# A change to a kernel

A Trainium2 kernel in Tile. Each change is traced through the code before it is run; then its result is given, and at the end why.

## The inputs

From the reference program:

~~~python
D_MODEL = 1024
BATCH = 1
SEQ = 128
DEPTH = 1
DEC_BATCH = 1
DEC_SEQ = 1024
PAST_LEN = 128
GRID_W = 64
N_HEADS_A = 8
DK_A = 64
DV_A = 2 * DK_A
E_A = N_HEADS_A * DV_A
N_HEADS_R = 8
DK_R = 64
DV_R = 2 * DK_R
E_R = N_HEADS_R * DV_R
CHUNK = 128
Q_BLOCK = 128
ROPE_BASE = 10000.0
QA_W = N_HEADS_A * 2 * DK_A
KA_W = N_HEADS_A * 2 * DK_A
VA_W = E_A
ZA_W = E_A
QR_W = N_HEADS_R * DK_R
KR_W = N_HEADS_R * DK_R
VR_W = E_R
ZR_W = E_R
IN_W = QA_W + KA_W + VA_W + ZA_W + QR_W + KR_W + VR_W + ZR_W
IN_SPLITS = (QA_W, QA_W + KA_W, QA_W + KA_W + VA_W, QA_W + KA_W + VA_W + ZA_W,
             QA_W + KA_W + VA_W + ZA_W + QR_W, QA_W + KA_W + VA_W + ZA_W + QR_W + KR_W,
             QA_W + KA_W + VA_W + ZA_W + QR_W + KR_W + VR_W)
DEEPNORM_ALPHA = (2.0 * DEPTH) ** 0.25
DEEPNORM_BETA = (8.0 * DEPTH) ** -0.25
MOD_EPS = 1e-6
LN_EPS = 1e-5
kernel_name = "diff_retention_adaln_prefix_step"
F32 = jnp.float32
_first_inputs = setup_inputs
~~~

The reference program's inputs, by name, type and shape:

~~~text
x_prompt: float32 [1, 128, 1024]
x_sample: float32 [1, 1024, 1024]
cache_attn_k: float32 [1, 1, 128, 8, 128]
cache_attn_v: float32 [1, 1, 128, 8, 128]
state_ret_fwd: float32 [1, 1, 8, 64, 128]
state_ret_bwd: float32 [1, 1, 8, 64, 128]
c: float32 [1, 1024]
c_ctx: float32 [1024]
w_mod: float32 [1, 1024, 3072]
b_mod: float32 [1, 3072]
w_in: float32 [1, 1024, 7168]
lam_params: float32 [1, 4, 64]
subln_g: float32 [1, 128]
ret_decay: float32 [1, 2, 8]
ret_gn_g: float32 [1, 1024]
w_pa: float32 [1, 1024, 1024]
w_pr: float32 [1, 1024, 1024]
w_gate: float32 [1, 1024, 2048]
b_gate: float32 [1, 2048]
w_out: float32 [1, 1024, 1024]
ln_g: float32 [1, 1024]
ln_b: float32 [1, 1024]
~~~

## The kernel

This version passes the check below. Parts that the changes do not touch are left out, as marked.

~~~python
import heapq
import math
from contextlib import ExitStack
import numpy as np
import concourse.bass as bass
import concourse.tile as tile
from concourse import mybir
from concourse._compat import with_exitstack
F32 = mybir.dt.float32
F32R = mybir.dt.float32r
AF = mybir.ActivationFunctionType
ALU = mybir.AluOpType
AX = mybir.AxisListType
PSUM = bass.MemoryType.PSUM
P = 128
D = 1024
KT = D // P
NL = 1024
NT = NL + P
NTILE = NT // P
NH = 8
CW = 384
# ... lines 23 to 31 left out
class Sched:
    LAG = 0.2
    def __init__(self):
        self.t = 0.0
        self.e = {"act": 0.0, "dve": 0.0, "pool": 0.0}
        self.held = {"dve": [], "pool": []}
# ... lines 38 to 41 left out
        self.ready = {}
    def op(self, eng, cost, after=None, port=False):
        s = max(self.e[eng], self.t + self.LAG if after is None else after)
        if port:
            other = "pool" if eng == "dve" else "dve"
            mine, theirs = self.held[eng], self.held[other]
# ... lines 48 to 50 left out
            mine.append((s, s + cost))
# ... lines 52 to 55 left out
        self.e[eng] = s + cost
        return self.e[eng] + self.LAG
    def later(self, at, fn, tag=None):
# ... lines 59 to 61 left out
        if tag is not None:
            self.pend.setdefault(tag, []).append(h)
    @staticmethod
    def call(h):
        if h:
            h.pop()()
    def guard(self, tag, bufs):
        h = self.pend.get(tag, [])
        while len(h) >= bufs:
            self.call(h.pop(0))
# ... lines 72 to 80 left out
    def bank(self, tag):
        tok = [None]
        self.banks.setdefault(tag, []).append(tok)
# ... lines 84 to 92 left out
    def run(self, streams, until):
        live = self.live = list(streams)
        while not until():
            self.due()
            nxt = [self.q[0][0]] if self.q else []
            for g in live:
                r = self.ready.get(g, 0.0)
# ... lines 100 to 102 left out
                if r <= self.t:
                    try:
                        self.ready[g] = next(g)
# ... lines 106 to 108 left out
                nxt.append(r)
# ... lines 110 to 113 left out
def hybrid_step(ctx: ExitStack, tc: tile.TileContext, I: dict, O: dict):
# ... lines 115 to 124 left out
    def act(out, in_, func=AF.Copy, after=None, **kw):
        nc.scalar.activation(out, in_, func, **kw)
        extra = sum(not isinstance(v, (int, float)) for v in kw.values())
        return sch.op("act", 0.06 + out.free_size() / 1200 + 0.09 * extra, after)
    def in_sbuf(*aps):
        return all(a.tensor.space != PSUM for a in aps)
    def v_tt(out, a, b, op, after=None):
        nc.vector.tensor_tensor(out, a, b, op=op)
        return sch.op("dve", 0.07 + out.free_size() / 960, after, in_sbuf(a, b))
    def v_ts(out, a, s1, s2, op0, op1=None, after=None, fast=False):
        kw = {} if op1 is None else {"op1": op1}
        nc.vector.tensor_scalar(out, a, s1, s2, op0=op0, **kw)
        return sch.op("dve", 0.12 + out.free_size() / (1920 if fast else 960), after, in_sbuf(out, a))
    def v_stt(out, a, s, b, op0, op1, after=None, **kw):
        nc.vector.scalar_tensor_tensor(out, a, s, b, op0=op0, op1=op1, **kw)
        return sch.op("dve", 0.12 + a.free_size() / 960, after, in_sbuf(a, b))
    def v_recip(out, a, after=None):
        nc.vector.reciprocal(out, a)
        return sch.op("dve", 0.07 + out.free_size() * 0.00625, after)
    def v_bn(out, a, after=None):
        nc.vector.bn_stats(out, a)
        return sch.op("dve", 0.07 + a.free_size() / 960, after)
    def p_tt(out, a, b, op, after=None):
        nc.gpsimd.tensor_tensor(out, a, b, op=op)
        return sch.op("pool", 0.2 + out.free_size() * (0.17 if op == ALU.pow else 0.00205), after, True)
    def p_ts(out, a, s1, op0, after=None):
        nc.gpsimd.tensor_scalar(out, a, s1, None, op0=op0)
        return sch.op("pool", 0.2 + out.free_size() * 0.0013, after, True)
    def hi_of(out, src, after=None):
        return act(out, src, after=after)
    def lo_of(eng, out, src, hi, after=None):
        return (v_tt if eng == "v" else p_tt)(out, src, hi.bitcast(F32), ALU.subtract, after)
    def rstd_of(out, var, eps, after=None):
        f = p_ts(out, var, eps, ALU.add, after)
        return p_tt(out, out, mhalf[:, 0:out.free_size()], ALU.pow, f)
    def dma(out, in_):
        nc.sync.dma_start(out=out, in_=in_)
# ... lines 162 to 170 left out
    RSd = tc.dram_tile((NH, NTILE, P), F32, name="RSd")
    gated = tc.dram_tile((16, P), F32, name="gated")
    const = ctx.enter_context(tc.tile_pool(name="const", bufs=1))
    big = ctx.enter_context(tc.tile_pool(name="big", bufs=1))
    wp = ctx.enter_context(tc.tile_pool(name="wp", bufs=2))
    pz = ctx.enter_context(tc.tile_pool(name="pz", bufs=1))
    PS = {}
    def psum_pool(es, tag, bufs):
        pool = es.enter_context(tc.tile_pool(name="ps_" + tag, bufs=bufs, space=PSUM, reuse_waits="tile"))
        PS[tag] = (pool, bufs)
        sch.banks.pop(tag, None)
    def room(tag):
        return sch.room(tag, PS[tag][1])
    def psum(tag, shape=(P, 512)):
        return PS[tag][0].tile(list(shape), F32, tag=tag, name=tag), sch.bank(tag)
    def psum_now(tag):
        t, tok = psum(tag)
        tok[0] = 0.0
        return t
    psum_pool(ctx, "dn", 2)
    Y = big.tile([P, 2, KT, NT], F32R, name="Y")
    ident = const.tile([P, P], F32, name="ident")
    ones = const.tile([P, 2], F32, name="ones")
    mhalf = const.tile([P, 16], F32, name="mhalf")
    bg = const.tile([P, 16], F32, name="bg")
    bm = const.tile([P, 24], F32, name="bm")
    subg = const.tile([P, 1], F32, name="subg")
    gng = const.tile([P, NH], F32, name="gng")
    nlam = const.tile([P, 1], F32, name="nlam")
    class Job:
        def __init__(self, kind, srcs, rhs, evac, gate=None, pool2=None, pre=None, need=None):
            self.kind, self.srcs, self.rhs, self.evac = kind, srcs, rhs, evac
            self.gate, self.pool2, self.pre = gate, pool2, pre
            self.raw, self.hi, self.lo = [], [], []
            self.ready = 0.0
            self.need = need
        def load(self):
            for s in self.srcs:
# ... lines 209 to 223 stand in the diff
        def k_step(self, ps, hi, lo, k, cs):
            mm(ps, hi[0][:, k, :], self.rhs(k)[:, 0, cs], k == 0, False)
            mm(ps, hi[0][:, k, :], self.rhs(k)[:, 1, cs], False, False)
            mm(ps, lo[0][:, k, :], self.rhs(k)[:, 0, cs], False, k == KT - 1)
        def run(self):
            yield self.ready
            hi, lo = self.views()
            if self.kind == "W":
                for c in range(NC):
                    cs = slice(c * CW, (c + 1) * CW)
                    yield room("dn")
                    if self.pre is not None:
                        self.pre(c)
                    ps, tok = psum("dn")
                    for k in range(KT):
                        if self.need is not None and c == 0:
                            yield self.need(k)
                        self.k_step(ps[:, :CW], hi, lo, k, cs)
                        if k < KT - 1:
                            yield 0
                    tok[0] = self.evac(c, ps[:, :CW])
                    yield 0
            else:
                for i in range(NTILE):
                    ts = slice(i * P, (i + 1) * P)
                    yield room("dn")
                    ps, tok = psum("dn")
                    for k in range(KT):
                        h, l = hi[k // 4][:, k % 4, :], lo[k // 4][:, k % 4, :]
# ... lines 253 to 260 left out
    def dense(nxt, mark):
# ... lines 262 to 264 left out
        cur.split("v")
# ... lines 266 to 268 left out
        while cur is not None:
            if ahead is not None:
                ahead.split()
# ... lines 272 to 279 left out
    def y_of(k):
        return Y[:, :, k, :]
    def load_decays(dec, kx, lp):
        rd = I["ret_decay"]
        dma(dec[:, 0:16], rd.rearrange("d h -> (d h)").partition_broadcast(P))
        rp = rd.rearrange("d (q two) -> two d q", two=2)
        for r in range(2):
            dst = dec[r * 64:(r + 1) * 64, 16:24].rearrange("p (d q) -> p d q", d=2)
            dma(dst, rp[r].partition_broadcast(64))
            dma(dec[r * 64:(r + 1) * 64, 24:32], rd[r].partition_broadcast(64))
        dma(kx, I["ret_kexp"])
        dma(lp, I["lam_params"].partition_broadcast(P))
    def phase_h(first, load_decays):
        es = ExitStack()
        p0 = es.enter_context(tc.tile_pool(name="p0", bufs=1, reuse_waits="tile"))
        with es:
            xnT = p0.tile([P, KT, NT], F32, name="xnT")
            cond = p0.tile([P, KT, 2], F32, name="cond")
            sc = p0.tile([P, KT, 2], F32, name="sc")
            sh = p0.tile([P, KT, 2], F32, name="sh")
            m1 = p0.tile([P, KT, 2], F32, name="m1")
            def p0x(name):
                return p0.tile([P, D], F32, tag="xt", name=name, bufs=6)
            xt, wm = [], {}
            def load_x(i):
                if i in (6, 7):
                    t = pz.tile([P, NT], F32, tag="o_sb", name="xt", bufs=2)[:, :D]
                elif i == 8:
                    t = wp.tile([P, 1024], F32, tag="raw", name="raw", bufs=3)
                else:
# ... lines 310 to 333 stand in the diff
            act(sc, cond, AF.Tanh, scale=0.5)
            v_stt(sc, sc, 1.0, cond, ALU.add, ALU.mult)
            v_ts(sc, sc, 0.5, None, ALU.mult)
            nrm = {}
            def stats(i):
                st = p0.tile([P, 2, 6], F32, tag="st", name="st", bufs=2)
                for g in range(2):
                    v_bn(st[:, g, :], xt[i][:, g * 512:(g + 1) * 512])
                mv = p0.tile([P, 2], F32, tag="mv", name="mv", bufs=4)
                nc.vector.bn_aggr(mv, st)
                rs = p0.tile([P, 2], F32, tag="rs", name="rs", bufs=4)
                rstd_of(rs[:, 0:1], mv[:, 1:2], MOD_EPS)
                nrm[i] = (mv, rs)
            scb = []
            def cond_rows(r):
                scb.append(p0.tile([P, D], F32, name=f"scb{r}"))
                for g in range(2):
                    ps = psum_now("a")
# ... lines 352 to 382 stand in the diff
                    v_stt(rs[:, 1:2], mv[:, 0:1], -1.0, rs[:, 0:1], ALU.mult, ALU.mult)
                    act(xt[i], xt[i], AF.Identity, scale=rs[:, 0:1], bias=rs[:, 1:2])
                else:
                    v_ts(xt[i], xt[i], mv[:, 0:1], rs[:, 0:1], ALU.subtract, ALU.mult, fast=True)
            by = "vvavavavv"
            stats(0)
            stats(1)
            normalise(0)
            cond_rows(0)
            cond_rows(1)
            for i in range(NTILE):
                if i + 2 < NTILE:
                    stats(i + 2)
                if i + 1 < NTILE:
                    normalise(i + 1)
                for g in range(2):
                    tp = psum_now("tp")
                    for k in range(4):
                        kk = g * 4 + k
# ... lines 402 to 441 stand in the diff
                hi, lo = vw[n]
                for c in range(NC):
# ... lines 444 to 468 stand in the diff
        return last_parts
    def v_job(p, pool2):
        def evac(i, ps):
            hh = pz.tile([P, CW], F32R, tag="goh", name="vh", bufs=2)[:, :256].rearrange("p (h d) -> p h d", h=2)
            ll = pz.tile([P, CW], F32R, tag="gol", name="vl", bufs=2)[:, :256].rearrange("p (h d) -> p h d", h=2)
            p2 = ps.rearrange("p (h d) -> p h d", h=2)
            f = hi_of(hh, p2)
            f = lo_of("v", ll, p2, hh, f)
            if i == NTILE - 1:
                nv = pz.tile([P, CW], F32, tag="gt", name="nv", bufs=2)[:, :256]
                f = max(f, act(nv, ps))
                dma(O["nv"][:, p * 256:(p + 1) * 256], nv)
                done["v", 2 * p] = done["v", 2 * p + 1] = True
            vd = Vd.rearrange("h p s i d -> p s i h d")
            dma(vd[:, 0, 1 + i, 2 * p:2 * p + 2], hh.bitcast(F32))
            dma(vd[:, 1, 1 + i, 2 * p:2 * p + 2], ll.bitcast(F32))
            return f
        return Job("V", [I["w_va"][p, 0], I["w_va"][p, 1]], y_of, evac, pool2=pool2)
    def phase_a():
        es_ps = ExitStack()
        early = es_ps.enter_context(tc.tile_pool(name="early", bufs=1))
# ... lines 490 to 496 left out
        def r_job(nm, p):
            def evac(c, ps):
                cs = slice(c * CW, (c + 1) * CW)
                if nm == "qr":
                    R[nm, p] = P_A["qz"]
                    for e in range(2):
                        rows = slice(e * 64, (e + 1) * 64)
                        f = act(P_A["qz"][rows, e, cs], ps[rows])
# ... lines 505 to 511 left out
            return Job("W", [I["w_" + nm][p]], y_of, evac,
                       gate=lambda: 0.0 if p == 0 or ("core", 2 * p - 1) in done else None)
        def k_parts(dst, hb, lb):
            for m in range(2):
                r, o = slice(m * 64, m * 64 + 64), slice(64 - m * 64, 128 - m * 64)
                dma(dst(r, m), hb[r])
                dma(dst(o, m), lb[r])
        def qk_job(kind, h):
            k = kind == "k"
            st = {}
            def evac(c, ps):
# ... lines 523 to 539 left out
                f3 = p_tt(rt[:, :n], rt[:, :n], sw[:, :n], ALU.add, max(f2, f3))
                def fin():
                    ca = slice(c * CW, (c + 1) * CW)
                    if k:
                        f = hi_of(hh[:, ca], rt)
                        lo_of("p", ll[:, ca], rt, hh[:, ca], f)
                    else:
                        f = act(hh[:, ca], rt, scale=0.125)
                        v_stt(ll[:, ca], rt, 0.125, hh[:, ca].bitcast(F32), ALU.mult, ALU.subtract, f)
# ... lines 549 to 557 left out
            return Job("W", [I["w_ka" if k else "w_qa"][h]], y_of, evac)
        def load_small():
            dma(bg, I["b_gate"])
            dma(subg, I["subln_g"])
            dma(gng, I["ret_gn_g"])
# ... lines 563 to 565 left out
        first = [r_job("qr", 0), r_job("kr", 0)]
        todo.append(qk_job("k", 0))
        last_parts = phase_h(first, lambda: load_decays(dec, kx, lp))
# ... lines 569 to 582 left out
        def decays():
            dma(RE, I["ret_const"][:, 4:6])
            cst = pa.tile([P, 4, P], F32, tag="inn", name="cst", bufs=2)
            dma(cst, I["ret_const"][:, 0:4])
# ... lines 587 to 591 left out
            nc.vector.tensor_reduce(sm, lpr, axis=AX.X, op=ALU.add)
            yield sch.op("dve", 0.2)
            act(sm, sm, AF.Exp)
            tmp = pa.tile([P, NTILE, P], F32, tag="U", name="tmp")
            y, s, s2, acc, yc, ln, big_y = [tmp[:, n, 0:32] for n in range(7)]
            big_y = big_y.bitcast(mybir.dt.uint32)
            yield act(y, dec, AF.Exp, scale=math.log(2.0))
            v_tt(nlam, sm[:, 1:2], sm[:, 0:1], ALU.subtract)
            v_ts(nlam, nlam, LAM_INIT, None, ALU.subtract)
            v_ts(yc, y, 0.5, None, ALU.min)
            v_ts(s, yc, -1.0, 2.0, ALU.mult, ALU.add)
# ... lines 603 to 606 left out
            for n in (13, 11, 9, 7, 5, 3, 1):
                v_tt(acc, acc, s2, ALU.mult)
                v_ts(acc, acc, 1.0 / n, None, ALU.add)
            v_stt(lg, acc, -2.0, s, ALU.mult, ALU.mult)
            v_ts(big_y, y, 0.5, None, ALU.is_gt)
            v_ts(ln, y, -1.0, 1.0, ALU.mult, ALU.add)
# ... lines 613 to 617 left out
            v_ts(kdec, kdec, 0.125, None, ALU.mult)
            act(g128, lg[:, 24:32], AF.Exp, scale=float(P))
            for h in range(NH):
                ef = pz.tile([P, CW], F32, tag="tz", name="ef", bufs=2)
                eb = pa.tile([P, CW], F32, tag="rt", name="eb", bufs=2)
                act(ef[:, :P], cst[:, 0, :], AF.Exp, scale=lg[:, h:h + 1])
                yield act(eb[:, :P], cst[:, 1, :], AF.Exp, scale=lg[:, 8 + h:9 + h])
                v_tt(ef[:, :P], ef[:, :P], cst[:, 2, :], ALU.mult)
                v_tt(eb[:, :P], eb[:, :P], cst[:, 3, :], ALU.mult)
                v_tt(DT[:, h, :], ef[:, :P], eb[:, :P], ALU.add)
        def cache():
            ts = {}
            for n, nm in enumerate(("ck", "cv")):
                ts[nm] = pa.tile([P, NTILE * P], F32, tag=f"KD{n}", name="cache")
                dma(ts[nm][:, :NH * P], I[nm].rearrange("p h c -> p (h c)"))
            yield sch.t + 8.0
            for nm in ("ck", "cv"):
# ... lines 635 to 637 left out
                f = hi_of(hh.bitcast(F32R), t)
# ... lines 639 to 650 left out
        def vr_job(p):
            def evac(i, ps):
                if i == 0:
                    R["vr", p] = pa.tile([P, NTILE, 256], F32, tag="vr", name="vr")
                f = act(R["vr", p][:, i, :], ps)
                if i == NTILE - 1:
                    done["vr", p] = f
                return f
            return Job("V", [I["w_vr"][p, 0], I["w_vr"][p, 1]], y_of, evac, pool2=pw2)
# ... lines 660 to 662 left out
        def load_s0(h):
            if h < NH:
                S0[h] = pa.tile([P, P], F32, tag="s0", name="s0", bufs=2)
                dma(S0[h], I["s0"][h])
        def core():
# ... lines 668 to 670 left out
            for p in range(4):
# ... lines 672 to 674 left out
                for d in range(2):
                    rt_f = act(RT[:, d, :], RE[:, d, :], AF.Exp, scale=lg[:, 16 + d * 4 + p:17 + d * 4 + p])
                KD = [pa.tile([P, NTILE, 2, 64], F32, tag=f"KD{e}", name="KD") for e in range(2)]
                for g0, gn in GR:
# ... lines 679 to 682 left out
                    for e in range(2):
                        for d in range(2):
                            col = d * 8 + 2 * p + e
                            tok[0] = v_ts(KD[e][:, g0:g0 + gn, d, :], tp[:, :gn, e * 64:(e + 1) * 64],
                                          kdec[:, col:col + 1], None, ALU.mult)
                kd_f = tok[0]
                for e in range(2):
                    h = 2 * p + e
                    rows = slice(e * 64, (e + 1) * 64)
                    vs = slice(e * P, (e + 1) * P)
                    QD = pa.tile([P, NL], F32, tag="QD", name="QD")
                    for d in range(2):
                        qd_f = p_tt(QD[d * 64:(d + 1) * 64, :].rearrange("p (c i) -> p c i", i=P),
                                    qr[rows, e, :NL].rearrange("p (c i) -> p c i", i=P),
                                    RT[rows, d:d + 1, :].to_broadcast([64, NCH, P]), ALU.mult, rt_f)
# ... lines 698 to 704 left out
                    for g0, gn in (GR[2], GR[0], GR[1]):
# ... lines 706 to 715 left out
                        else:
                            u_tok.append(tok)
                    s_f = sch.t + 0.35
                    for c in range(NCH - 1):
                        b = NCH - 1 - c
                        fw, bw = (s0[0:64, :], s0[64:128, :]) if c == 0 else (SS[0:64, c, :], SS[64:128, b, :])
                        v_stt(SS[0:64, c + 1, :], fw, g128[0:64, h:h + 1], U[c][0:64], ALU.mult, ALU.add, s_f)
                        s_f = v_stt(SS[64:128, b - 1, :], bw, g128[64:128, h:h + 1], U[b][64:128], ALU.mult, ALU.add)
# ... lines 724 to 726 left out
                    osb = pa.tile([P, NTILE, P], F32, tag="U", name="osb")
                    stt = pa.tile([P, NTILE, 6], F32, tag="stt", name="stt")
                    mv = pa.tile([P, NTILE, 2], F32, tag="mvr", name="mvr")
                    outs, o_tok = {}, []
                    def inner(g0, gn):
# ... lines 732 to 736 left out
                        tok[0] = v_tt(t[:, :gn], ips[:, :gn], DT[:, h:h + 1, :].to_broadcast([P, gn, P]), ALU.mult)
                        return g0, gn, t, tok[0]
                    def outp(g0, gn, t, _):
                        ops, tok = psum("a", (P, 4, P))
                        for i in range(gn):
                            c = g0 + i
                            last = c == NTILE - 1
# ... lines 744 to 751 left out
                        o_tok.append(tok)
                        return f
                    todo = []
                    for g in GR:
                        yield room("a")
                        todo.append(inner(*g))
                        if len(todo) == 2:
                            yield max(todo[0][3], s_f, qd_f)
                            yield room("a")
                            outp(*todo.pop(0))
                    yield todo[0][3]
                    yield room("a")
                    f = outp(*todo.pop(0))
                    rstd = pa.tile([P, NTILE], F32, tag="rstd", name="rstd")
                    f = rstd_of(rstd, mv[:, :, 1], LN_EPS, f)
                    normed = [None]
                    def norm():
                        for c in range(NTILE):
                            normed[0] = v_ts(osb[:, c, :], outs[c], mv[:, c, 0:1], rstd[:, c:c + 1],
# ... lines 771 to 776 left out
                    for g0, gn in GR:
# ... lines 778 to 781 left out
                        tok[0] = act(on[:, g0 * P:(g0 + gn) * P].rearrange("p (c i) -> p c i", i=P), tp[:, :gn],
                                     scale=gng[:, h:h + 1])
# ... lines 784 to 800 left out
        dma(rc, I["rope_c"])
        dma(rsn, I["rope_s"])
# ... lines 803 to 809 left out
    def gate_out(c, ps, o, dst, h):
# ... lines 811 to 816 left out
        f = act(tz, ps, AF.Tanh, scale=0.5)
        if sch.e["dve"] <= f:
            f2 = f3 = v_stt(tz, tz, 1.0, ps, ALU.add, ALU.mult, f)
        else:
            f2, f3 = act(zc, ps), None
        def silu():
            f = f3 or v_stt(tz, tz, 1.0, zc, ALU.add, ALU.mult, f2)
            sch.later(p_tt(tz, tz, o, ALU.mult, f), fin, "tz")
        sch.later(f2, silu, "silu")
        def fin():
            ll = pz.tile([P, CW], F32R, tag="gol", name="gol", bufs=2)
            f = hi_of(hh, tz)
            lo_of("p", ll, tz, hh, f)
            dma(dst[0, h, :, cs], hh.bitcast(F32))
            dma(dst[1, h, :, cs], ll.bitcast(F32))
            if c == NC - 1:
                done["gate_out", h, dst is OAd] = True
        return f2
    def phase_b():
# ... lines 836 to 839 left out
        def load_x(k):
            for s in range(2):
                dma(X[k][:, s, :].bitcast(F32), ORd[s, k])
            done["x", k] = sch.t + 6.0
        def load_k(h):
# ... lines 845 to 848 left out
            else:
                X[h - NH] = t[:, :, :NT]
                if ("gate_out", h - NH, False) in done:
                    load_x(h - NH)
        vseq = [(h, g) for h in range(NH) for g in range(3)]
        def load_v():
            if vseq:
                h, g = vseq.pop(0)
# ... lines 857 to 873 left out
        def softmax_stream():
            n = 0
            yield sch.t + 20.0
            for si, (h, c) in enumerate(seq):
                if c == 0:
                    eps[h] = pb.tile([P, NTILE], F32, tag="eps", name="eps", bufs=3)
# ... lines 880 to 887 left out
                for t in range(2 if lat else 1):
# ... lines 889 to 893 left out
                    def fin(E=E, s=s, w=w, e2=eps[h][:, 2 * c + t:2 * c + t + 1]):
                        r = pb.tile([P, 2], F32, tag="r", name="r", bufs=3)
                        v_recip(r[:, 0:1], s[:, 1:2])
                        v_stt(r[:, 1:2], s[:, 0:1], nlam, r[:, 0:1], ALU.mult, ALU.mult)
# ... lines 898 to 906 left out
                    for m in range(2):
# ... lines 908 to 916 left out
                        def exps(m=m, ps=ps[:, :nb, :kw], tok=tok, f=f, E=E, s=s, nm=nm, fin=fin, nb=nb, kw=kw):
                            tok[0] = act(E[m][:, :nb * kw].rearrange("p (b k) -> p b k", b=nb), ps, AF.Exp, after=f,
                                         bias=nm[:, m:m + 1], accum_out=s[:, m:m + 1])
# ... lines 920 to 924 left out
        def rms(h, o_sb, ms):
            yield lambda: ms[1] if len(ms) == 2 else None
            rs = pb.tile([P, NTILE], F32, tag="rs", name="rs", bufs=2)
            f = v_tt(rs, ms[0], eps[h], ALU.add)
            yield p_tt(rs, rs, mhalf[:, :NTILE], ALU.pow, f)
            yield room("tp")
            tp, tok = psum("tp")
            tpose(tp[0:NTILE, :P], rs)
            rt = pb.tile([NTILE, P], F32, tag="rst", name="rst")
            tok[0] = act(rt, tp[0:NTILE, :P])
            dma(RSd[h], rt)
            rb = []
            for c in range(NC):
                rb.append(pb.tile([P, CW], F32, tag="rec", name="rb", bufs=2))
# ... lines 939 to 948 left out
        def pv_stream():
# ... lines 950 to 953 left out
            for h in range(NH):
                yield lambda: 0.0 if h < 2 or ("gate_out", h - 2, True) in done else None
                o_sb = pz.tile([P, NT], F32, tag="o_sb", name="o_sb", bufs=2)
                ms = [pb.tile([P, NTILE], F32, tag="ms", name="ms", bufs=2)]
                sch.spawn(rms(h, o_sb, ms))
                for c in range(5):
# ... lines 960 to 968 left out
                    tiles = list(range(9)) if lat else [0]
                    groups = [tiles[i:i + 2] for i in range(0, len(tiles), 2)]
                    o = None
                    def pv(g):
                        for kt, hi, lo in g[0]:
                            V, vk = (Vt[h, kt // 3], kt % 3) if lat else (Vt[h, 3], 0)
                            first, last = kt == tiles[0], kt == tiles[-1]
                            mm(o[:, :n], V[:, 0, vk, :], hi, first, False)
                            mm(o[:, :n], V[:, 0, vk, :], lo, False, False)
                            mm(o[:, :n], V[:, 1, vk, :], hi, False, last)
# ... lines 979 to 981 left out
                    for g in groups:
                        yield room("tp")
                        tp, tok = psum("tp", (P, 2, 256))
                        for i, kt in enumerate(g):
                            for q in range(nq):
                                tpose(tp[:, i, q * P:(q + 1) * P], ws[q][:, kt * P:(kt + 1) * P])
                        hi = pb.tile([P, 2, 256], F32R, tag="wTh", name="wTh", bufs=2)
                        lo = pb.tile([P, 2, 256], F32R, tag="wTl", name="wTl", bufs=2)
                        m = len(g)
                        f = hi_of(hi[:, :m, :n], tp[:, :m, :n])
                        def low(lo=lo[:, :m, :n], tp=tp[:, :m, :n], hi=hi[:, :m, :n], f=f, tok=tok):
                            tok[0] = lo_of("v", lo, tp, hi, f)
# ... lines 994 to 1000 left out
                        prev = ([(kt, hi[:, i, :n], lo[:, i, :n]) for i, kt in enumerate(g)], lambda tok=tok: tok[0])
# ... lines 1002 to 1014 left out
                    otok[0] = act(o_sb[:, cs], o[:, :n], scale=subg)
                    def post(sq=sq, c=c, nq=nq, ms=ms, f=otok[0]):
# ... lines 1017 to 1022 left out
                        tok[0] = v_ts(ms[0][:, 2 * c:2 * c + nq], sp[:, 0:2 * nq:2], 1.0, None, ALU.mult)
                        if c == 4:
                            ms.append(tok[0])
# ... lines 1026 to 1028 left out
        def vt_job(h):
            def evac(c, ps):
                t = pz.tile([P, CW], F32, tag="gt", name="vt", bufs=2)
                f = act(t, ps)
                def turn():
# ... lines 1034 to 1040 left out
                    f2 = hi_of(hh, tp[:, :CW])
# ... lines 1042 to 1045 left out
                    def low():
                        tok[0] = lo_of("v", ll, tp[:, :CW], hh, f2)
                        for s, v in enumerate((hh, ll)):
# ... lines 1049 to 1054 left out
            return Job("W", [I["w_vat"][h - LATE_V]], y_of, evac)
        def z_job(h):
            def evac(c, ps):
                return gate_out(c, ps, OS[h][:, c * CW:(c + 1) * CW], OAd, h)
            return Job("W", [I["w_za"][h]], y_of, evac, gate=lambda: done.get(("attn", h)))
        def zr_job(h):
# ... lines 1061 to 1066 left out
            return Job("W", [I["w_zr"][h]], y_of, evac, pre=pre)
        def g_job(j):
            def evac(c, ps):
                t = pz.tile([P, CW], F32, tag="gt", name="gt", bufs=2)
                f = act(t, ps, AF.Tanh, scale=0.5, bias=bg[:, j:j + 1])
                dma(Gd[j, :, c * CW:(c + 1) * CW], t)
                return f
            return Job("W", [I["w_gate"][j]], y_of, evac)
        D_ = {}
        def merge_in(kind, j, c):
            if c == NC:
                j, c = j + 1, 0
            if j == KT:
                kind, j = kind + 1, 0
            if kind == 2 or (kind, j, c) in D_:
# ... lines 1082 to 1084 left out
            dma(g, Gd[8 + j if kind == 0 else j, :, cs])
            if kind == 0:
                D_[kind, j, c] = g
            else:
                m = pz.tile([P, CW], F32, tag="tz", name="tz", bufs=2)
                dma(m, Td[j, :, cs])
                D_[kind, j, c] = g, m
        def pr_job(j):
            def pre(c):
                merge_in(0, j, c)
                if c:
                    dma(Y[:, c - 1, j, :].bitcast(F32), OAd[c - 1, j])
            def evac(c, ps):
                t = D_[0, j, c]
                f = v_stt(t, t, 1.0, ps, ALU.add, ALU.mult)
# ... lines 1100 to 1102 left out
            return Job("W", [I["w_pr"][j]], lambda k: X[k], evac, pre=pre,
                       need=lambda k: lambda: done.get(("x", k)))
        def w_out_load(n):
            if n in (3, 4):
                r = D_["pd"].tile([P, D], F32, tag="y", name="wo", bufs=2)
            else:
                r = wp.tile([P, 1024], F32, tag="raw", name="raw", bufs=3)
            dma(r, I["w_out"][n // 4, n % 4])
            D_["wo", n] = r
        def w_out_split(n):
            g, k2 = divmod(n, 4)
            r3 = D_.pop(("wo", n)).rearrange("p (k c) -> p k c", k=2)
            hs = Y[:, 0, 2 * k2:2 * k2 + 2, g * 512:(g + 1) * 512]
            ls = Y[:, 1, 2 * k2:2 * k2 + 2, g * 512:(g + 1) * 512]
            f = hi_of(hs, r3)
            lo_of("v" if n % 2 else "p", ls, r3, hs, f)
        def pa_job(j):
# ... lines 1120 to 1126 left out
            def evac(c, ps):
                cs = slice(c * CW, (c + 1) * CW)
                tr, tm = D_[1, j, c]
                f = v_stt(tr, tr, 1.0, ps, ALU.add, ALU.mult)
                v_tt(tr, tr, tm, ALU.add)
                f2 = hi_of(X[j][:, 0, cs], tr, sch.e["dve"] + 0.15)
                lo_of("v", X[j][:, 1, cs], tr, X[j][:, 0, cs], f2)
# ... lines 1134 to 1141 left out
            return Job("W", [I["w_pa"][j]], y_of, evac, pre=pre)
        gates = list(range(16))
        zs = list(range(NH))
        zrs = list(range(NH))
        prs = list(range(8))
        pas = list(range(8))
        spare = 2
        late_v = [4, 5, 6, 7]
        def nxt():
            if late_v and len(gates) <= (13,13,11,11,)[-len(late_v)]:
                return vt_job(late_v.pop(0))
            if zs and ("z", zs[0]) in done:
                return z_job(zs.pop(0))
            if len(gates) > 14:
                return g_job(gates.pop(0))
            free = len(gates) - (0 if "B" in done else spare)
            if free > 0 and len(gates) > 2 * len(zrs) + 6:
                return g_job(gates.pop(0))
            if zrs:
                return zr_job(zrs.pop(0))
            if free > 0:
                return g_job(gates.pop(0))
            if zs:
                return z_job(zs.pop(0))
            if gates:
                return g_job(gates.pop(0))
            if prs:
                return pr_job(prs.pop(0))
            if pas:
                return pa_job(pas.pop(0))
# ... lines 1172 to 1174 left out
        kx = es_k.enter_context(tc.tile_pool(name="kx", bufs=1, reuse_waits="tile"))
        es = ExitStack()
        pb = es.enter_context(tc.tile_pool(name="pb", bufs=1, reuse_waits="tile"))
# ... lines 1178 to 1185 left out
        pd = es_d.enter_context(tc.tile_pool(name="pd", bufs=1, reuse_waits="tile"))
# ... lines 1187 to 1191 left out
        def x_loads():
            for k in range(KT):
                if ("x", k) not in done:
                    yield lambda: 0.0 if ("gate_out", k, False) in done else None
                    load_x(k)
                    yield sch.t + 3.6
        def ada_gate():
            yield lambda: 0.0 if ("gate_out", NH - 1, True) in done else None
            yield sch.t + 5.0
            scb = [pz.tile([P, NT], F32, tag="o_sb", name="o_sb", bufs=2) for _ in range(2)]
            junk = pd.tile([P, D], F32, tag="gl", name="junk", bufs=1)
            for r in range(2):
                dma(scb[r][:, :D], I["cond_rows"][r].partition_broadcast(P))
            yield sch.t + 4.0
            for r in range(2):
                f = act(junk, scb[r][:, :D], AF.Tanh, scale=0.5)
                v_stt(scb[r][:, :D], junk, 1.0, scb[r][:, :D], ALU.add, ALU.mult, f)
# ... lines 1209 to 1211 left out
            for j in range(KT + 1):
                if j < KT:
                    ws.append(pd.tile([P, D], F32, tag="y", name="gw", bufs=2))
                    dma(ws[j], I["w_adag"][j])
# ... lines 1216 to 1219 left out
                for r in range(2):
                    v_stt(junk, ws[j], 0.5, scb[r][:, :D], ALU.mult, ALU.mult, accum_out=gc[:, r, j:j + 1])
                    yield sch.t + 2.0
            for r in range(2):
                f = v_tt(gc[:, r, :], gc[:, r, :], bm[:, 16:24], ALU.add)
# ... lines 1225 to 1232 left out
            gl = D_["gl"] = pd.tile([P, D], F32, tag="gl", name="gl", bufs=1)
            dma(gl, gated[0:8].rearrange("t d -> (t d)").partition_broadcast(P))
            for nm in ("ln_g", "ln_b"):
                yield sch.t + 3.0
                t = D_[nm] = pz.tile([P, NT], F32, tag="o_sb", name="o_sb", bufs=2)
                dma(t[:, :D], I[nm].partition_broadcast(P))
        sch.run([x_loads(), ada_gate(), stream], lambda: "D" in done)
# ... lines 1240 to 1242 left out
        lng, lnb = D_["ln_g"][:, :D], D_["ln_b"][:, :D]
        def out_stream():
            T = {}
            WS = [512] * (NTILE - 1) + [256]
            def begin(i):
                sch.guard("y", 2)
                y = pd.tile([P, D], F32, tag="y", name="y", bufs=2)
                xt = wp.tile([P, 1024], F32, tag="raw", name="raw", bufs=3)
                dma(xt, I["x"][i])
                gl = D_["gl"]
                if i == NTILE - 1:
                    gl = wp.tile([P, 1024], F32, tag="raw", name="raw", bufs=3)
                    dma(gl, gated[8:16].rearrange("t d -> (t d)").partition_broadcast(P))
                sm = pz.tile([P, CW], F32R, tag="gol", name="sm", bufs=2).bitcast(F32)
                n = D // WS[i]
                T[i] = y, xt, gl, sm[:, 0:6 * n].rearrange("p (g s) -> p g s", g=n), sm[:, 24:26], sm[:, 26:27], []
            def part(i, c0, w):
                ts, gs = slice(i * P, (i + 1) * P), slice(c0, c0 + w)
                y, xt, gl, st, mv, rs, pcs = T[i]
# ... lines 1262 to 1264 left out
                for k in range(KT):
                    mm(ps, X[k][:, 0, ts], Y[:, 0, k, gs], k == 0, False)
                    mm(ps, X[k][:, 0, ts], Y[:, 1, k, gs], False, False)
                    mm(ps, X[k][:, 1, ts], Y[:, 0, k, gs], False, k == KT - 1)
# ... lines 1269 to 1271 left out
                v_stt(ps, xt[:, gs], ALPHA, ps, ALU.mult, ALU.add)
                n = w // WS[i]
                for q in range(n):
                    f = v_bn(st[:, c0 // WS[i] + q, :], ps[:, q * WS[i]:(q + 1) * WS[i]])
                pcs.append((ps, tok, gs))
                if gs.stop < D:
# ... lines 1278 to 1280 left out
                for ps, tok, gs in pcs:
                    tok[0] = v_stt(y[:, gs], ps, mv[:, 0:1], lng[:, gs], ALU.subtract, ALU.mult)
                def fin():
                    for _, _, gs in pcs:
                        v_stt(y[:, gs], y[:, gs], rs, lnb[:, gs], ALU.mult, ALU.add)
                        dma(O["y"][i, :, gs], y[:, gs])
                sch.later(f, fin, "y")
            order = [(0, 0), (1, 0), (0, 512), (1, 512)] + [(i, g) for i in range(2, NTILE) for g in (0, 512)]
            order = [(i, g, 512) for i, g in order[:-1]] + [(NTILE - 1, 512, 256), (NTILE - 1, 768, 256)]
            for i, g, w in order:
                if g == 0:
                    begin(i)
                yield from part(i, g, w)
# ... lines 1294 to 1299 left out
    with tc.manual_schedule():
        b = phase_b()
        later_jobs = next(b)
        stream = dense(lambda: todo.pop(0) if todo else later_jobs(), "D")
# ... lines 1304 to 1306 left out
def _constants():
    f = np.float32
    n_freq = 16
    inv = (f(ROPE_BASE) ** (-np.arange(n_freq, dtype=f) / f(n_freq))).astype(f)
    n = np.arange(NL)
    ang = np.concatenate([(n // GRID_W).astype(f)[:, None] * inv, (n % GRID_W).astype(f)[:, None] * inv], axis=-1)
    cos, sin = np.cos(ang).astype(f), np.sin(ang).astype(f)
    pair = (np.arange(P) % 64) // 2
    sign = np.where(np.arange(P) % 2 == 0, -1.0, 1.0).astype(f)
    rope_c = np.ascontiguousarray(cos[:, pair].T)
    rope_s = np.ascontiguousarray(sin[:, pair].T * sign[:, None])
    j, i = np.arange(P)[:, None], np.arange(P)[None, :]
    tab = np.zeros((P, 6, P), f)
    tab[:, 0] = np.maximum(i - j, 0)
    tab[:, 1] = np.maximum(j - i, 0)
# ... lines 1322 to 1325 left out
    kexp = np.zeros((P, 16), f)
    kexp[:, :8] = (P - 1 - np.arange(P))[:, None]
    kexp[:, 8:] = np.arange(P)[:, None]
    return {"rope_c": rope_c, "rope_s": rope_s, "ident": np.eye(P, dtype=f), "ret_const": tab, "ret_kexp": kexp}
def _cols(w):
    n = w.shape[1] // P
    return w.reshape(KT, P, n, P).transpose(2, 1, 0, 3).reshape(n, P, KT * P)
def _rows(w, width, per):
    g = w.shape[1] // width
    return w.reshape(KT // per, per, P, g, width).transpose(3, 0, 2, 1, 4).reshape(g, KT // per, P, per * width)
def _col(v):
    return v.reshape(-1, P).T
def _layout(a):
    w_in = a["w_in"][0]
    names = (("qa", 1024), ("ka", 1024), ("va", 1024), ("za", 1024), ("qr", 512), ("kr", 512), ("vr", 1024), ("zr", 1024))
    out, off = {}, 0
    for nm, n in names:
        w = w_in[:, off:off + n]
        off += n
        if nm == "va":
            out["w_vat"] = _cols(w[:, LATE_V * P:])
            w = w[:, :LATE_V * P]
        out["w_" + nm] = _rows(w, 256, 4) if nm in ("va", "vr") else _cols(w)
# ... lines 1349 to 1355 stand in the diff
    out["b_mod"] = _col(a["b_mod"][0])
    out["cond_rows"] = np.stack([a["c"][0], a["c_ctx"]])
    out["ck"] = a["cache_attn_k"][0, 0].transpose(2, 1, 0)
    out["cv"] = a["cache_attn_v"][0, 0]
    out["s0"] = np.concatenate([a["state_ret_fwd"][0, 0], a["state_ret_bwd"][0, 0]], axis=1)
    out["lam_params"] = a["lam_params"][0]
    out["subln_g"] = a["subln_g"][0].reshape(P, 1)
    out["ret_decay"] = a["ret_decay"][0]
    out["ret_gn_g"] = _col(a["ret_gn_g"][0])
    out["w_pa"] = _cols(a["w_pa"][0])
    out["w_pr"] = _cols(a["w_pr"][0])
    out["w_gate"] = _cols(a["w_gate"][0])
    out["b_gate"] = _col(a["b_gate"][0])
    out["w_out"] = _rows(a["w_out"][0], 512, 2)
    out["ln_g"] = a["ln_g"][0]
    out["ln_b"] = a["ln_b"][0]
    out.update(_constants())
    return out
_OUTS = {"y": (NTILE, P, D), "nk": (NH, P, P), "nv": (P, D), "st": (NH, P, P)}
def kernel(**inputs):
    import concourse.bacc as _bacc
# ... lines 1377 to 1381 left out
    for name, a in _layout({k: np.asarray(v) for k, v in inputs.items()}).items():
        a = np.ascontiguousarray(a)
        arrays[f"in_{name}"] = a
        ins[name] = nc.dram_tensor(f"in_{name}", a.shape, _mybir.dt.from_np(a.dtype), kind="ExternalInput").ap()
    for name, shape in _OUTS.items():
        outs[name] = nc.dram_tensor(f"out_{name}", shape, _mybir.dt.float32, kind="ExternalOutput").ap()
# ... lines 1388 to 1390 left out
    y = r["out_y"].reshape(NT, D)
    nk = r["out_nk"].transpose(2, 0, 1).reshape(1, 1, P, NH, P)
    nv = r["out_nv"].reshape(1, 1, P, NH, P)
    st = r["out_st"]
    return (
        np.ascontiguousarray(y[NL:]).reshape(1, P, D),
        np.ascontiguousarray(y[:NL]).reshape(1, NL, D),
        np.ascontiguousarray(nk),
        np.ascontiguousarray(nv),
        np.ascontiguousarray(st[:, :64]).reshape(1, 1, NH, 64, P),
        np.ascontiguousarray(st[:, 64:]).reshape(1, 1, NH, 64, P),
    )
~~~

## The check

Each version is built for the chip and then run in the instruction-level simulator with its race detector on. The run must end, and the outputs must be finite and agree with the reference within bounds. A version can fail by a data race, a semaphore race, a deadlock, NaN or inf, wrong values, a read of memory that it has not written, or a refusal by the build. The simulator fills memory that was never written with NaN and refuses most reads of bytes that still belong to an earlier tile. Tile gives a tile its slot at its first write; tiles of one tag take their slots in the order in which the code first writes them, while other ready work may be reordered; a deadlock over slots is found when the kernel is built.

## Change 1, to the kernel above

~~~diff
--- before.py
+++ after.py
@@ -209,15 +209,16 @@
                 r = wp.tile([P, 1024], F32, tag="raw", name="raw", bufs=3)
                 dma(r, s)
                 self.raw.append(r)
+        def split_hi(self, i=0):
+            self.hi.append((self.pool2 if i else wp).tile([P, 1024], F32R, tag="whi", name="whi"))
+            self.ready = hi_of(self.hi[i], self.raw[i])
+        def split_lo(self, eng="p", i=0):
+            self.lo.append((self.pool2 if i else wp).tile([P, 1024], F32R, tag="wlo", name="wlo"))
+            self.ready = lo_of(eng, self.lo[i], self.raw[i], self.hi[i], self.ready)
         def split(self, eng="p"):
-            for i, r in enumerate(self.raw):
-                pool = self.pool2 if i else wp
-                h = pool.tile([P, 1024], F32R, tag="whi", name="whi")
-                l = pool.tile([P, 1024], F32R, tag="wlo", name="wlo")
-                f = hi_of(h, r)
-                self.ready = lo_of(eng, l, r, h, f)
-                self.hi.append(h)
-                self.lo.append(l)
+            for i in range(len(self.raw)):
+                self.split_hi(i)
+                self.split_lo(eng, i)
         def views(self):
             n = KT if self.kind == "W" else 4
             return [[t.rearrange("p (k c) -> p k c", k=n) for t in x] for x in (self.hi, self.lo)]
@@ -310,24 +311,29 @@
                     t = p0x("xt")
                 dma(t, I["x"][i])
                 xt.append(t)
-            def load_wm(kind, j):
-                t = wm[kind, j] = p0x("wm")
-                dma(t, I["w_" + kind][j])
-            GS = ((2, 4), (4, KT))
+            def load_shift(j):
+                t = wm["shift", j] = p0x("wm")
+                dma(t, I["w_shift"][j])
+            GS = ((0, 4), (0, 2), (2, 6))
             def load_wk(g, k):
                 a, b = GS[g]
                 n = 8 // (b - a)
-                t = p0x("wk") if (g, k) in ((1, 4), (1, 6)) else p0.tile([P, D], F32, tag="wk", name="wk", bufs=3)
+                t = p0x("wk") if k == 6 or g == 1 else p0.tile([P, D], F32, tag="wk", name="wk", bufs=3)
                 t = t.rearrange("p (k c) -> p k c", k=n)
-                dma(t, I["w_scale_k"][k:k + n, :, (a - 2) * P:(b - 2) * P].rearrange("k p c -> p k c"))
+                dma(t, I["w_scale_k" if g else "w_mod01"][k:k + n, :, a * P:b * P].rearrange("k p c -> p k c"))
                 for i in range(n):
                     wm[g, k + i] = t[:, i, :]
+            load_x(0)
             dma(cond, I["cond"])
-            load_x(0)
+            load_x(1)
             dma(ident, I["ident"])
             dma(bm, I["b_mod"])
-            for i in range(1, NTILE):
+            for i in range(2, NTILE):
                 load_x(i)
+                if i in (2, 3, 5):
+                    load_wk(0, {2: 0, 3: 2, 5: 4}[i])
+                if i == 7:
+                    load_wk(0, 6)
             junk = p0.tile([P, D], mybir.dt.bfloat16, name="junk")
             nc.gpsimd.memset(ones, 1.0 / P)
             nc.gpsimd.memset(mhalf, -0.5)
@@ -352,31 +358,30 @@
                     for k in range(4):
                         mm(ps[:, k * P:(k + 1) * P], sc[:, 4 * g + k, r:r + 1].to_broadcast([P, P]), ident, True, True)
                     act(scb[r][:, g * 512:(g + 1) * 512], ps)
-            def by_rows(kind, j):
-                d = m1 if kind == "scale" else sh
+            def by_rows(j):
                 for r in range(2):
-                    v_stt(junk, wm[kind, j], 1.0, scb[r], ALU.mult, ALU.mult, accum_out=d[:, j, r:r + 1])
-                if kind == "scale":
-                    v_ts(d[:, j, :], d[:, j, :], bm[:, 8 + j:9 + j], 1.0, ALU.add, ALU.add)
-                else:
-                    v_ts(d[:, j, :], d[:, j, :], bm[:, j:j + 1], None, ALU.add)
+                    v_stt(junk, wm["shift", j], 1.0, scb[r], ALU.mult, ALU.mult, accum_out=sh[:, j, r:r + 1])
+                v_ts(sh[:, j, :], sh[:, j, :], bm[:, j:j + 1], None, ALU.add)
             scale_ps = {}
             def scale_k(g, k):
                 n = (GS[g][1] - GS[g][0]) * P
                 if k == 0:
-                    scale_ps[g] = psum_now("tp")
+                    scale_ps[g] = psum_now("tp" if g else "dn")
                 mm(scale_ps[g][0:2, :n], sc[:, k, :], wm[g, k], k == 0, k == KT - 1)
             def scale_cols(g):
-                a, b = GS[g]
+                n = GS[g][1] - GS[g][0]
                 rows = p0.tile([2, 512], F32, tag="rows", name="rows")
-                act(rows[:, :(b - a) * P], scale_ps[g][0:2, :(b - a) * P])
+                act(rows[:, :n * P], scale_ps[g][0:2, :n * P])
                 tp = psum_now("tp")
-                for j in range(b - a):
+                for j in range(n):
                     nc.tensor.transpose(tp[:, 2 * j:2 * j + 2], rows[:, j * P:(j + 1) * P], ident[0:2, 0:2])
                     sch.t += 0.107
-                v_stt(m1[:, a:b, :], tp[:, 0:2 * (b - a)].rearrange("p (j r) -> p j r", r=2), 1.0,
-                      bm[:, 8 + a:8 + b].rearrange("p (j o) -> p j o", o=1).to_broadcast([P, b - a, 2]),
-                      ALU.add, ALU.add)
+                for j0, dst, a, m, one in (((0, m1, 0, 2, 1.0), (2, sh, 0, 2, 0.0)), ((0, m1, 2, 2, 1.0),),
+                                           ((0, m1, 4, 4, 1.0),))[g]:
+                    c0 = 8 + a if one else a
+                    v_stt(dst[:, a:a + m, :], tp[:, 2 * j0:2 * (j0 + m)].rearrange("p (j r) -> p j r", r=2), one,
+                          bm[:, c0:c0 + m].rearrange("p (j o) -> p j o", o=1).to_broadcast([P, m, 2]),
+                          ALU.add, ALU.add)
             def normalise(i):
                 mv, rs = nrm.pop(i)
                 if by[i] == "a":
@@ -402,40 +407,44 @@
                         tpose(tp[:, k * P:(k + 1) * P], xt[i][:, kk * P:(kk + 1) * P])
                     act(xnT[:, g * 4:(g + 1) * 4, i * P:(i + 1) * P],
                         tp.rearrange("p (k c) -> p k c", k=4))
+                if i in (2, 4, 5, 7):
+                    for k in range({2: 0, 4: 2, 5: 4, 7: 6}[i], {2: 2, 4: 4, 5: 6, 7: 8}[i]):
+                        scale_k(0, k)
+                if i == 7:
+                    for n in range(2):
+                        first[n].split_hi()
+                    scale_cols(0)
                 if i == 2:
-                    load_wm("scale", 0)
-                    load_wm("shift", 0)
                     first[0].load()
                     first[1].load()
-                    for k in range(0, KT, 4):
-                        load_wk(0, k)
-                    load_wm("scale", 1)
-                    load_wm("shift", 1)
-            first[0].split()
-            first[1].split()
-            for k in range(KT):
-                scale_k(0, k)
-            load_wm("shift", 2)
-            for k in range(0, KT, 2):
-                load_wk(1, k)
-            load_decays()
-            by_rows("scale", 0)
-            by_rows("shift", 0)
-            later_loads = [("shift", j) for j in range(3, KT)]
+                    load_shift(2)
+                    load_wk(1, 0)
+                    load_wk(1, 4)
+                    load_shift(3)
+                    for k in range(0, KT, 2):
+                        load_wk(2, k)
+            for n in range(2):
+                first[n].split_lo("v")
+            later_loads = list(range(4, KT))
             def mod(j):
                 hf = pz.tile([P, NT], F32, tag="o_sb", name="hf", bufs=2)
                 for r, (a, b) in enumerate(((0, NL), (NL, NT))):
-                    act(hf[:, a:b], xnT[:, j, a:b], AF.Identity, scale=m1[:, j, r:r + 1], bias=sh[:, j, r:r + 1])
+                    if j:
+                        act(hf[:, a:b], xnT[:, j, a:b], AF.Identity, scale=m1[:, j, r:r + 1], bias=sh[:, j, r:r + 1])
+                    else:
+                        v_ts(hf[:, a:b], xnT[:, j, a:b], m1[:, j, r:r + 1], sh[:, j, r:r + 1], ALU.mult, ALU.add,
+                             fast=True)
                 hi_of(Y[:, 0, j, :], hf)
-                lo_of("p" if j < KT - 1 else "v", Y[:, 1, j, :], hf, Y[:, 0, j, :])
-                if j + 2 < KT:
-                    by_rows("shift", j + 2)
-                    if later_loads:
-                        load_wm(*later_loads.pop(0))
-            by_rows("scale", 1)
-            by_rows("shift", 1)
+                if j == 0:
+                    by_rows(2)
+                lo_of("v", Y[:, 1, j, :], hf, Y[:, 0, j, :])
+                if 0 < j < KT - 2:
+                    by_rows(j + 2)
+                if later_loads:
+                    load_shift(later_loads.pop(0))
+                    if not later_loads:
+                        load_decays()
             mod(0)
-            scale_cols(0)
             acc = [[psum_now(("dn", "dn", "a", "a", "a", "a")[3 * n + c]) for c in range(NC)] for n in range(2)]
             vw = [j.views() for j in first]
             def k_part(n, k, part):
@@ -444,25 +453,26 @@
                     ps, cs = acc[n][c][:, :CW], slice(c * CW, (c + 1) * CW)
                     if part == 0:
                         mm(ps, hi[0][:, k, :], Y[:, 0, k, cs], k == 0, False)
+                    elif part == 1:
                         mm(ps, lo[0][:, k, :], Y[:, 0, k, cs], False, False)
                     else:
                         mm(ps, hi[0][:, k, :], Y[:, 1, k, cs], False, k == KT - 1)
             for k in range(KT - 2):
                 mod(k + 1)
-                for part in range(2):
+                for part in range(3):
                     for n in range(2):
                         k_part(n, k, part)
-                if k < 3:
-                    for q in range(3 * k, min(3 * k + 3, KT)):
-                        scale_k(1, q)
-                if k == 2:
-                    scale_cols(1)
+                    if part == 0 and k < 3:
+                        for q in range(KT) if k == 0 else range(4 * k - 4, 4 * k):
+                            scale_k(min(k + 1, 2), q)
+                if k in (0, 2):
+                    scale_cols(1 if k == 0 else 2)
                 if k == 2:
                     next(stream)
             mod(KT - 1)
         def last_parts(n):
             for k in (KT - 2, KT - 1):
-                for part in range(2):
+                for part in range(3):
                     k_part(n, k, part)
             for c in range(NC):
                 first[n].evac(c, acc[n][c][:, :CW])
@@ -1349,7 +1359,7 @@
     out["x"] = np.concatenate([a["x_sample"][0], a["x_prompt"][0]], axis=0).reshape(NTILE, P, D)
     out["cond"] = np.stack([a["c"][0], a["c_ctx"]]).reshape(2, KT, P).transpose(2, 1, 0)
     wm = a["w_mod"][0]
-    out["w_scale"] = wm[:, D:D + 2 * P].T.reshape(2, P, D)
+    out["w_mod01"] = np.concatenate([wm[:, D:D + 2 * P], wm[:, :2 * P]], axis=1).reshape(8, P, 4 * P)
     out["w_scale_k"] = wm[:, D + 2 * P:2 * D].reshape(8, P, D - 2 * P)
     out["w_shift"] = wm[:, :D].T.reshape(8, P, D)
     out["w_adag"] = wm[:, 2 * D:].T.reshape(8, P, D)
~~~

### Trace

1. The diff in order.
 - `Job.split` becomes `split_hi` and `split_lo`, on tags `whi`, `wlo`.
 - `load_wm` becomes `load_shift`. `GS` gets three groups, and `load_wk` picks `w_mod01` or `w_scale_k` and tag `xt` or `wk`.
 - The x loads are interleaved with `load_wk(0, ..)`.
 - `by_rows` handles shift only. `scale_ps[0]` moves to PSUM tag `dn`. `scale_cols` writes `m1` and `sh`.
 - The transpose loop now issues `scale_k(0, ..)`, the hi splits, `scale_cols(0)` and later loads.
 - `mod` uses the Vector engine for j = 0 and for every lo half, and calls `load_decays` at its last load.
 - `k_part` has three parts. The scale groups run inside k = 0..2.
 - The host `w_scale` becomes `w_mod01`.

2. Splits. `split_hi(i)` appends `hi[i]`, then reads `raw[i]`; `split_lo` reads `hi[i]`. For a two-source job the index selects `pool2` at i = 1, as before. For `first`, `split_hi()` runs at i == 7 and `split_lo("v")` after the loop, so each `hi[0]` and `lo[0]` exists once before `views()`. Nothing is appended twice.

3. Group shapes. g = 0: a, b = 0, 4, so n = 2 and the tile is [P, 2, 512]; the source is `w_mod01[k:k+2, :, 0:512]`. The host builds 256 scale columns plus 256 shift columns, 1024 x 512, reshaped to (8, P, 512): it matches. g = 1: n = 4, columns 0:256 of `w_scale_k`, which are scale blocks 2 and 3. g = 2: n = 2, columns 256:768, scale blocks 4 to 7. The 768-wide source is just covered.

4. Could the `xt` ring of six hang? First writes in order are x0..x5 (0 to 5), wk(0,6) (6), shift2 (7), wk(1,0) (8), wk(1,4) (9), shift3 (10), wk(2,6) (11), shift4..7 (12 to 15). wk(0,6) is issued before x8 and takes x0's slot, so the sync queue stalls until x0 is transposed. x0's transposes need x0, `ident`, `mhalf` and `cond_rows` (cond), and the engines ahead of them need x1 and x2. All those loads precede wk(0,6) on the queue. x8 is first needed by `stats(8)` at i = 6. No cycle forms there.

5. The loads issued at i == 2. shift2 takes x1's slot and wk(1,0) takes x2's, both transposed. wk(1,4) waits for x3's transposes and shift3 for x4's, at i = 3 and 4. wk(2,0) reuses wk(0,0), whose `scale_k(0, 0..1)` is issued just above. wk(2,2) waits for `scale_k(0, 2..3)` at i = 4, and wk(2,4) for i = 5. wk(2,6) waits for x5. Does any awaited reader need a load behind these? Its x tiles, wk(0,2), wk(0,4) and both raw weights precede them. The old code likewise put shift1 into x3's slot at i == 2 before x3's transposes; the stronger closure here is the dependency walk, which ends without a loop.

6. Late shift loads. shift4 (mod 0) takes wk(0,6), last read at i = 7. shift5 (mod 1) takes shift2, read by `by_rows(2)` in mod 0. shift6 (mod 2, k = 1) and shift7 (mod 3, k = 2) take wk(1,0) and wk(1,4), both read by `scale_k(1, 0..7)` at k = 0. All of these readers are issued earlier.

7. PSUM. Tag `dn` has two slots: `scale_ps[0]`, then acc[0][0], then acc[0][1]. The third tile needs `scale_ps[0]` back, and its last reader is the `act(rows..)` in `scale_cols(0)` at i == 7, before the accumulators. `scale_ps[1]` opens and closes within k = 0. `scale_ps[2]` opens at k = 1 and is evacuated at k = 2. For groups 1 and 2, one `tp` is copied out before `scale_cols` takes another, as before. Each group has its own bank, so a first matmul clears, by the Trainium skill's PSUM page, only its own 2 KiB bank's bits. The interleaving of scale groups with transposes or accumulators is harmless.

8. Do the scale trips count right? k = 0: `range(8)` with g = 1. k = 1: g = min(2, 2) = 2, q = 0..3. k = 2: g = min(3, 2) = 2, q = 4..7. For g = 0: 0,1 at i = 2; 2,3 at 4; 4,5 at 5; 6,7 at 7. Start at q = 0 and stop at 7 in each.

9. `scale_cols`. g = 0: tp 0:4 goes to `m1[0:2]` with `bm[8:10]` plus 1; tp 4:8 goes to `sh[0:2]` with `bm[0:2]` plus 0. g = 1: `m1[2:4]`, `bm[10:12]`. g = 2: `m1[4:8]`, `bm[12:16]`. `n` transposes fill 2n columns: 8, 4, 8. The `rows` tile is [2, 512] and g = 0 fills it exactly. Only one PSUM tensor input is present in each `v_stt`, which the engine allows.

10. Who writes `m1` and `sh` before `mod` reads them? mod 0 and mod 1: `scale_cols(0)`. mod 2 (k = 1): `m1` from `scale_cols(1)` after k = 0, `sh[2]` from `by_rows(2)` in mod 0. mod 3 (k = 2): `sh[3]` from mod 1. mod 4 (k = 3): `m1[4]` from `scale_cols(2)` after k = 2, `sh[4]` from mod 2. mod 7: `sh[7]` from `by_rows(7)` in mod 5, its load issued in mod 3. Every column is written first.

11. `mod(0)` on the Vector engine: two [P, 1] fp32 scalars, mult then add, equal to scale and bias on ScalarE. The skill's Vector page asks two pointer scalars to share a dtype; they do. The lo half through `v_tt` into an F32R `Y` was already used for j = 7. `by_rows(2)` between hi and lo writes only `junk` and `sh[2]`.

12. `k_part`: part 0 starts at k == 0 with hi times Y hi, part 1 adds lo times Y hi, part 2 adds hi times Y lo and stops at KT-1. `last_parts` also uses `range(3)`, so no product is lost for k = 6, 7. All three products appear once per k.

13. `load_decays` fires once, in mod 3, when the list of 4..7 empties. That is before `next(stream)` at k == 2 and before `decays()`. `dec`, `kx`, `lp` keep a writer ahead of their readers. The allocation of `dec` is in left-out lines, untouched.

14. Space: `xt` stays 6, `wk` 3, `rows` [2, 512]; no tile is added. `w_scale` has no remaining printed reader.

15. Weighing: the riskiest access is wk(0,6) claiming x0's slot before x0's readers are issued. It is closed by x0, cond, x1, ident and x2 all preceding it on the sync queue. Second is the `dn` slot reuse, closed by `scale_cols(0)` at i == 7. No fault was met, so the forecast is a pass.

Verdict before the run: it passes the check (chance of passing: 87 in 100).

### Result

The version passed the check.

## Why change 1 passed

A near version deadlocked:

~~~text
DeadlockException: Deadlock detected!
Tile dn_445 (needed by I-446, InstMatmult from kernel.py::121) is waiting for a slot of tag 'dn' (without tag= or offset=, a tile's tag is its name) of pool 'ps_dn' (bufs=2); all of that tag's slots are held by dn_423, dn_424.
Tile wm_513 (needed by I-514, InstDMACopy from kernel.py::161) is waiting for a slot of tag 'xt' of pool 'p0' (bufs=6); all of that tag's slots are held by wk_265, wk_267, wk_277, wm_421, wm_437, wm_480.
If the tiles on a line above must be live at the same time, raise bufs= for their tag or give some of them another tag.
  line 1398, in kernel: with _tile.TileContext(nc) as tc:
~~~

From that version to this one:

~~~diff
--- before.py
+++ after.py
@@ -367,5 +367,5 @@
                 n = (GS[g][1] - GS[g][0]) * P
                 if k == 0:
-                    scale_ps[g] = psum_now("tp" if g == 2 else "dn")
+                    scale_ps[g] = psum_now("tp" if g else "dn")
                 mm(scale_ps[g][0:2, :n], sc[:, k, :], wm[g, k], k == 0, k == KT - 1)
             def scale_cols(g):
~~~

The tight place is PSUM tag `dn`, built by `psum_pool(ctx, "dn", 2)`. In first-write order it serves `scale_ps[0]` (i == 2), then `acc[0][0]` and `acc[0][1]` in part 0 of k = 0. The first is finished when `scale_cols(0)` copies it out at i == 7. The two accumulators hold both slots through k = 7, until `first[n].evac` in `last_parts`.

`scale_k(1, 0)` comes directly after part 0 of k = 0. The line `psum_now("tp" if g else "dn")` puts that group in `tp`. In the near version, `"tp" if g == 2 else "dn"` made it a third live `dn` tile. The message shows this: `dn_445` waits while `dn_423` and `dn_424` (likely the accumulators) hold both slots. Their release needs later `mod` calls, and those need `m1[2:4]` from this same group.

The second line of the message is likely the consequence. `wk_265` and `wk_267`, likely group 1's weights, are never read, so `wm_513` finds no `xt` slot.

The rule, a tile waits until a slot of its tag is released, comes from the message. The `bufs` of `tp` is left out. The previous kernel also held one `tp` tile until `scale_cols` copied it out.

On a chip. No chip run of this version is shown, and a pass in the simulator leaves that open.

The trace in hindsight. Step 7 decided it: it counts `dn` as `scale_ps[0]` plus two accumulators and places group 1's release within k = 0. Step 15 ranked the reuse of `dn` second; the near run broke on that tag, though at group 1's tile behind the accumulators and not at the reuse of `scale_ps[0]`'s slot.

Step 6's "shift6 (mod 2, k = 1) and shift7 (mod 3, k = 2) take wk(1,0) and wk(1,4)" does not fit the near version. The near message lists three `wm` tiles beside `wk_265` and `wk_267`; by the load order the third is likely shift6, in the slot that `by_rows(3)` in mod 1 freed. Its conclusion, that the readers are issued earlier, holds.

The pass settles the `xt` order for the build.

To carry over. When a change moves a short-lived PSUM tile between tags, list that tag's tiles in first-write order and check that no long-lived accumulators fill all its slots at the tile's first write, especially when their release depends on that tile's result.
